# A change to a kernel

A Trainium2 kernel in Tile for eight cores. Each change is traced through the code before it is run; then its result is given, and at the end why.

## The inputs

From the reference program:

~~~python
D_MODEL = 1024
BATCH = 1
SEQ = 256
DEPTH = 2
N_MIXERS = 2
HEAD_DIM = 64
N_MIX_HEADS = 12
W_MIX = N_MIX_HEADS * HEAD_DIM
N_MEM_HEADS = 4
W_MEM = N_MEM_HEADS * HEAD_DIM
N_MEM = 256
GMLP_CHUNK = 128
MOBA_BLOCK = 256
MOBA_TOPK = 3
MOBA_Q_BLOCK = 64
D_FF = int(math.ceil(8 * D_MODEL / 3 / 256) * 256)
ALPHA = (2.0 * DEPTH) ** 0.25
BETA = (8.0 * DEPTH) ** -0.25
LN_EPS = 1e-5
kernel_name = "hybrid_gmlp_moba_memxattn_deepnorm"
_drawn_inputs = setup_float32
def setup_float32(seed: int = 0) -> dict:
    key = jax.random.key(0)
    ks = jax.random.split(key, 16)
    n_a = (DEPTH + 1) // 2
    n_b = DEPTH // 2
    D = D_MODEL
    nrm = jax.random.normal
    f32 = jnp.float32
    return {
        "x": nrm(ks[0], (BATCH, SEQ, D), f32),
        "mem": nrm(ks[1], (BATCH, N_MEM, D), f32),
        "a_w_in": nrm(ks[2], (n_a, D, 2 * W_MIX + W_MEM), f32) * D ** -0.5,
        "a_ln_v_g": 1.0 + 0.02 * nrm(ks[3], (n_a, W_MIX), f32),
        "a_ln_v_b": 0.02 * nrm(ks[4], (n_a, W_MIX), f32),
        "a_w_s": nrm(ks[5], (n_a, N_MIX_HEADS, GMLP_CHUNK, GMLP_CHUNK), f32) * GMLP_CHUNK ** -0.5,
        "a_b_s": 1.0 + 0.1 * nrm(ks[6], (n_a, N_MIX_HEADS, GMLP_CHUNK), f32),
        "b_w_in": nrm(ks[7], (n_b, D, 3 * W_MIX + W_MEM), f32) * D ** -0.5,
        "w_mem_kv": nrm(ks[8], (DEPTH, D, 2 * W_MEM), f32) * D ** -0.5,
        "w_mix_out": nrm(ks[9], (DEPTH, W_MIX + W_MEM, D), f32) * (W_MIX + W_MEM) ** -0.5 * BETA,
        "ln_mix_g": 1.0 + 0.02 * nrm(ks[10], (DEPTH, D), f32),
        "ln_mix_b": 0.02 * nrm(ks[11], (DEPTH, D), f32),
        "w_ffn_in": nrm(ks[12], (DEPTH, D, 2 * D_FF), f32) * D ** -0.5,
        "w_ffn_out": nrm(ks[13], (DEPTH, D_FF, D), f32) * D_FF ** -0.5 * BETA,
        "ln_ffn_g": 1.0 + 0.02 * nrm(ks[14], (DEPTH, D), f32),
        "ln_ffn_b": 0.02 * nrm(ks[15], (DEPTH, D), f32),
    }
def setup_float32(seed=0):
    import zlib
    import numpy as np
    out = dict(_drawn_inputs(seed))
    spreads = {}
    factors = {'a_ln_v_g': 99.127, 'a_ln_v_b': 97.308, 'a_b_s': 9.893, 'mem': 3.043, 'w_mem_kv': 2.908}
    for name, (base, spread) in spreads.items():
        noise = np.random.default_rng([zlib.crc32(name.encode()), seed]).standard_normal(out[name].shape)
        drawn = base * np.exp(spread * noise) if base else spread * noise
        out[name] = __import__('jax').numpy.asarray(drawn.astype(out[name].dtype))
    for name, factor in factors.items():
        out[name] = (out[name] * factor).astype(out[name].dtype)
    return out
def setup_inputs():
    return {k: jnp.asarray(v).astype(jnp.bfloat16) for k, v in setup_float32(0).items()}
~~~

## The kernel

This version passes the check below.

~~~python
import concourse.bass as bass
from concourse import mybir
BF = mybir.dt.bfloat16
HF = mybir.dt.float16
F32 = mybir.dt.float32
I32 = mybir.dt.int32
AF = mybir.ActivationFunctionType
OP = mybir.AluOpType
AX = mybir.AxisListType
D = 1024
KT = 8
W_MIX = 768
D_FF = 2816
FF = 352
ALPHA = 4.0 ** 0.25
EPS = 1e-5
BIG = -1.0e30
FT = [(0, 128), (128, 128), (256, 96)]
def input_shard_spec():
    return {"w_ffn_out": (None, ("core_a", "core_b", "hbm"), None)}
ENG = mybir.EngineType
ORDER = """
tA:2 tB tA vA pad:2 tB w_pr:2 vA tB vA w_pr:2 w_fg0 wfA:5 vB:3 w_fg0 vA:2 tM0:2 vB w_fg0 tM1 vA vB w_fg0 w_mo0 w_fu0 vB w_fu0 tM1 vs q cg q km cg sg
w_fu0 km mv pad sg m1 mv m1 m0 w_fu0 lp:2 cg w_fo1:2 m1 u m0 m1 sg u m1 m0 u:2 w_fo1 wfA m0 cg wfA:4 cg sg u w_fg1 cg g1:2 w_fg1 m1:2 m0:4 g0:3 m0:2
wfA:4 g0 g1 w_fg1:2 m1:2 c0 g0:2 c0 m1 g1:2 wfA:2 lA0 w_fo0:2 xA0 g1 lA0 c0 lA0 wfB lA0:4 ms lA0 wfB:3 lB0 fA0 lA0:2 c0 w_fo0 w_fu1:4 xB0 lA0 fA0:2
lB0:5 w_b:3 lA0:5 fA0:4 lB0:5 w_b lB0:4 fA0:5 fB0:3 lB0 fA0:2 fB0:2 w_b fB0 w_b fB0:2 fA0:14 fB0:10 w_b w_mk:2 w_mo1 fA0:2 c1 fB0:9 lA1 c1:2 lA1:2 c1
wfB cb fB0:2 xA1 fB0 cb lA1 wfB mk lA1:2 cb lA1 mw cb lA1:5 mk aA:2 mw lA1:4 aA:8 lB1 xB1 aA wfA aA:2 wfA:2 aA:2 wfA:2 aA:3 lB1:3 aA lB1 aA:3 lB1 aA:2
lB1 aA lB1 aA lB1:5 aB:2 aA lB1:2 aB:5 lB1 aB:15 aA:4 aB aA wfA:12 aA:2 wfA:5 aA:3 aB:6 wfA:8 aB:2 wfA:6 lA2 aB:2 xA2 aB lA2 wfB:5 aB lA2:2 aB:2 lA2:3
fA1:3 lB2 lA2:7 fA1 xB2 fA1 lA2:2 lB2:8 fA1:3 lB2 fA1:6 lB2:4 fB1:4 lB2:2 fB1:2 fA1:4 fB1:2 fA1:7 fB1:3 fA1:3 fB1:7 fA1:2 fB1:12 lA3:4 wfB:12 lB3
lA3:2 lB3:3 lA3:7 lB3:2 lA3:3 wfA:7 lA3:2 lB3:12 lA3 lB3
"""
class Recorder:
    def __init__(self, eng, box):
        self.eng, self.box = eng, box
    def __getattr__(self, name):
        f = getattr(self.eng, name)
        def call(*a, **k):
            r = f(*a, **k)
            if hasattr(r, "ins"):
                self.box[0] = r
            return r
        return call
def advance(g, n):
    for _ in range(n):
        if next(g, StopIteration) is StopIteration:
            return
def drain(g):
    for _ in g:
        pass
def kernel(tc, ins, outs):
    nc = tc.nc
    with tc.sbuf_pool(name="const", bufs=1) as cp, tc.sbuf_pool(name="wts", bufs=1) as wp, \
            tc.sbuf_pool(name="act", bufs=1) as ap, tc.sbuf_pool(name="tmp", bufs=2) as tp, \
            tc.psum_pool(name="psA", bufs=4) as pA, tc.psum_pool(name="psO", bufs=2) as pO, \
            tc.psum_pool(name="psY", bufs=1) as pY, \
            tc.manual_schedule(engines={ENG.PE, ENG.DVE, ENG.Activation, ENG.Pool, ENG.SP}):
        body(tc, nc, ins, outs[0], cp, wp, ap, tp, pA, pO, pY)
def body(tc, nc, ins, out, cp, wp, ap, tp, pA, pO, pY):
    groups = [list(range(8))]
    box = [None]
    sp, act, V, g = nc.sync, Recorder(nc.scalar, box), Recorder(nc.vector, box), nc.gpsimd
    mm = Recorder(nc.tensor, box).matmul
    def wk(ap_):
        return ap_.rearrange("(k p) c -> p k c", p=128)
    def copy_act(o, i, scale=1.0):
        return act.activation(o, i, AF.Copy, scale=scale)
    def bankA(dt=F32, cols=512):
        return pA.tile([128, cols], dt, name="a")
    ybank = [pY.tile([128, 512], F32, name=f"y{h}") for h in range(2)]
    xT = ap.tile([128, KT, 256], BF, name="xT")
    memT = ap.tile([128, KT, 256], BF, name="memT")
    xP = ap.tile([128, 2, D], BF, name="xP")
    memP = ap.tile([128, 2, D], BF, name="memP")
    sp.dma_start(out=xP[:, 0, :], in_=ins["x"][0][0:128, :])
    sp.dma_start(out=xP[:, 1, :], in_=ins["x"][0][128:256, :])
    pq = nc.scalar.partition_id()
    hq = pq // 2
    idn = cp.tile([128, 128], BF, name="idn")
    idh = cp.tile([128, 128], HF, name="idh")
    onesf = cp.tile([128, 128], BF, name="ones")
    onesm = cp.tile([128, 128], BF, name="onesm")
    mskQ = cp.tile([128, 128], BF, name="mskQ")
    mskK = cp.tile([128, 128], BF, name="mskK")
    tril = cp.tile([128, 128], BF, name="tril")
    sel = cp.tile([128, 16], BF, name="sel")
    V.memset(onesf[:], 1.0)
    V.memset(onesm[:], 1.0 / D)
    V.memset(mskQ[:], 0.0)
    V.memset(mskK[:], 0.0)
    g.affine_select(out=idn[:], in_=onesf[:], compare_op=OP.is_equal, fill=0.0, base=0, pattern=[[-1, 128]], channel_multiplier=1)
    g.affine_select(out=tril[:], in_=onesf[:], compare_op=OP.is_ge, fill=0.0, base=0, pattern=[[1, 128]], channel_multiplier=-1)
    pid = sp.partition_id()
    hp = pid // 2
    a_in = wk(ins["a_w_in"][0])
    b_in = wk(ins["b_w_in"][0])
    Wv0 = wp.tile([128, KT, 96], BF, name="Wv0")
    Wu0 = wp.tile([128, KT, 96], BF, name="Wu0")
    Wq0 = wp.tile([128, KT, 64], BF, name="Wq0")
    Wkm = [wp.tile([128, KT, 64], BF, name=f"Wkm{l}") for l in range(2)]
    Wvm = [wp.tile([128, KT, 32], BF, name=f"Wvm{l}") for l in range(2)]
    ws = wp.tile([128, 2, 128], BF, name="ws")
    bs = wp.tile([128, 2, 128], BF, name="bs")
    lvg = wp.tile([128, 96], BF, name="lvg")
    lvbB = wp.tile([128, 96], BF, name="lvbB")
    prow = wp.tile([128, 128], BF, name="prow")
    V.memset(bs[:], 0.0)
    V.memset(lvg[:], 0.0)
    V.memset(prow[64:128, :], 0.0)
    Wmo = [wp.tile([128, D], BF, name=f"Wmo{l}") for l in range(2)]
    Wg = [wp.tile([128, KT, FF], BF, name=f"Wfg{l}") for l in range(2)]
    Wu = [wp.tile([128, KT, FF], BF, name=f"Wfu{l}") for l in range(2)]
    Wo = [wp.tile([128, 3, D], BF, name=f"Wo{l}") for l in range(2)]
    W1 = wp.tile([128, KT, 480], BF, name="W1")
    Wq1, Wk1, Wv1, Wqm1 = W1[:, :, 0:128], W1[:, :, 128:256], W1[:, :, 256:352], W1[:, :, 352:480]
    wkv = [wk(ins["w_mem_kv"][l]) for l in range(2)]
    nc.scalar.dma_start(out=Wv0[:, :, 0:64], in_=a_in[:, :, bass.ds(pq * 64 + 768, 64)])
    nc.scalar.dma_start(out=Wv0[:, :, 64:96], in_=a_in[:, :, bass.ds(pq * 32 + 1280, 32)])
    nc.scalar.dma_start(out=Wq0[:], in_=a_in[:, :, bass.ds(hq * 64 + 1536, 64)])
    nc.scalar.dma_start(out=Wkm[0][:], in_=wkv[0][:, :, bass.ds(hq * 64, 64)])
    for h in range(2):
        sp.dma_start(out=memP[:, h, :], in_=ins["mem"][0][h * 128:h * 128 + 128, :])
    sp.dma_start(out=Wu0[:, :, 0:64], in_=a_in[:, :, bass.ds(pid * 64, 64)])
    sp.dma_start(out=Wu0[:, :, 64:96], in_=a_in[:, :, bass.ds(pid * 32 + 512, 32)])
    sp.dma_start(out=Wvm[0][:], in_=wkv[0][:, :, bass.ds(pid * 32 + 256, 32)])
    def load_mo(l):
        w = ins["w_mix_out"][l]
        return [sp.dma_start(out=Wmo[l][0:64, :], in_=w[bass.ds(pid * 64, 64), :]),
                sp.dma_start(out=Wmo[l][64:96, :], in_=w[bass.ds(pid * 32 + 512, 32), :]),
                sp.dma_start(out=Wmo[l][96:128, :], in_=w[bass.ds(pid * 32 + 768, 32), :])]
    def load_fi(l, k0):
        w = wk(ins["w_ffn_in"][l])
        return [sp.dma_start(out=Wg[l][:, k0:k0 + 4, :], in_=w[:, k0:k0 + 4, bass.ds(pid * FF, FF)]),
                sp.dma_start(out=Wu[l][:, k0:k0 + 4, :], in_=w[:, k0:k0 + 4, bass.ds(pid * FF + D_FF, FF)])]
    def load_fo(l):
        w2 = ins["w_ffn_out"][l]
        return [sp.dma_start(out=Wo[l][0:rn, i, :], in_=w2[r0:r0 + rn, :]) for i, (r0, rn) in enumerate(FT)]
    def ld(dst, src):
        return [sp.dma_start(out=dst, in_=src)]
    fi = [wk(ins["w_ffn_in"][l]) for l in range(2)]
    def fg(l, k0):
        return ld(Wg[l][:, k0:k0 + 2, :], fi[l][:, k0:k0 + 2, bass.ds(pid * FF, FF)])
    def fu(l, k0):
        return ld(Wu[l][:, k0:k0 + 2, :], fi[l][:, k0:k0 + 2, bass.ds(pid * FF + D_FF, FF)])
    def fo(l, i):
        r0, rn = FT[i]
        return ld(Wo[l][0:rn, i, :], ins["w_ffn_out"][l][r0:r0 + rn, :])
    def bw(dst, c0, n):
        return ld(dst, b_in[:, :, bass.ds(c0, n)])
    later = dict(
        pr=[lambda i=i, nm=nm: ld(prow[16 * i:16 * i + 16, :], ins[nm].rearrange("l (k p) -> (l k) p", p=128))
            for i, nm in enumerate(["ln_mix_g", "ln_mix_b", "ln_ffn_g", "ln_ffn_b"])],
        mo0=[lambda: load_mo(0)],
        fg0=[lambda k=k: fg(0, k) for k in (0, 2, 4, 6)],
        fu0=[lambda k=k: fu(0, k) for k in (0, 2, 4, 6)],
        fo0=[lambda i=i: fo(0, i) for i in range(3)],
        b=[lambda: bw(Wq1[:, :, 0:64], pid * 64, 64),
           lambda: bw(Wq1[:, :, 64:128], hp * 64 + 512, 64),
           lambda: bw(Wqm1[:, :, 64:128], hp * 64 + 2304, 64),
           lambda: bw(Wk1[:, :, 0:64], pid * 64 + 768, 64),
           lambda: bw(Wk1[:, :, 64:128], hp * 64 + 1280, 64),
           lambda: bw(Wv1[:, :, 0:64], pid * 64 + 1536, 64),
           lambda: bw(Wv1[:, :, 64:96], pid * 32 + 2048, 32)],
        mk=[lambda: ld(Wkm[1][:], wkv[1][:, :, bass.ds(hp * 64, 64)]),
            lambda: ld(Wvm[1][:], wkv[1][:, :, bass.ds(pid * 32 + 256, 32)])],
        mo1=[lambda: load_mo(1)],
        fg1=[lambda k=k: fg(1, k) for k in (0, 2, 4, 6)],
        fu1=[lambda k=k: fu(1, k) for k in (0, 2, 4, 6)],
        fo1=[lambda i=i: fo(1, i) for i in range(3)])
    def weights_gen(group):
        for f in later[group]:
            for d in f():
                tc.add_manual_dep(d.ins, box[0].ins.name, mybir.DependencyInfo(mybir.DependencyClass.Sync, mybir.DependencyReason.DATA), reason="weights in the order of their use")
            yield
    Vx = ap.tile([128, 2, 4, 33], BF, name="Vx")
    Vmx = ap.tile([128, 2, 2, 33], BF, name="Vmx")
    V.memset(Vx[:], 1.0)
    V.memset(Vmx[:], 1.0)
    nc.scalar.preload_act_table_set("exp_and_others")
    V.tensor_copy(idh[:], idn[:])
    with nc.allow_low_precision("0/1 selector"):
        V.tensor_reduce(out=sel[:], in_=idn[:].rearrange("p (r q) -> p q r", r=8), axis=AX.X, op=OP.add)
    prm = cp.tile([128, 4, 2, 8], F32, name="prm")
    gbt = cp.tile([128, 2, 2, 8, 2], HF, name="gbt")
    gsc = cp.tile([128, 4, 2, 8], F32, name="gsc")
    st_own = ap.tile([128, 2, 2], F32, name="st_own")
    st_all = ap.tile([128, 8, 2, 2], F32, name="st_all")
    NST = 4
    pb = [[ap.tile([128, D], BF, name=f"pb{s}{h}") for h in range(2)] for s in range(NST)]
    rc = [[ap.tile([128, D], BF, name=f"rc{s}{h}") for h in range(2)] for s in range(NST)]
    xs = [[ap.tile([128, 8, 16], HF, name=f"xs{s}{h}") for h in range(2)] for s in range(NST)]
    xg = [[ap.tile([128, 8, 8, 16], HF, name=f"xg{s}{h}") for h in range(2)] for s in range(NST - 1)]
    fin = [ap.tile([128, D], BF, name=f"fin{h}") for h in range(2)]
    xa = [[ap.tile([128, 8, 16], HF, name=f"xa{s}{h}") for h in range(2)] for s in range(NST)]
    Dsel = cp.tile([128, 2, 8], F32, name="Dsel")
    cgb = cp.tile([128, 2], F32, name="cgb")
    V.tensor_reduce(out=Dsel[:], in_=idn[:, 0:64].rearrange("p (a l k) -> p l k a", a=4, l=2), axis=AX.X, op=OP.add)
    V.tensor_reduce(out=cgb[:], in_=idn[:, 0:64].rearrange("p (t i q) -> p i t q", t=2, i=2), axis=AX.XY, op=OP.add)
    V.tensor_scalar(out=cgb[:, 0:1], in0=cgb[:, 0:1], scalar1=-0.375 * ALPHA, scalar2=None, op0=OP.mult)
    V.tensor_scalar(out=cgb[:, 1:2], in0=cgb[:, 1:2], scalar1=ALPHA, scalar2=None, op0=OP.mult)
    mrow = [[ap.tile([128, 8, 16], HF, name=f"mrow{s}{h}") for h in range(2)] for s in range(NST)]
    for r in mrow[1:]:
        for t in r:
            V.memset(t[:], 0.0)
    sto = [[ap.tile([128, 24], F32, name=f"sto{s}{h}") for h in range(2)] for s in range(NST - 1)]
    sta = [[ap.tile([128, 8, 24], F32, name=f"sta{s}{h}") for h in range(2)] for s in range(NST - 1)]
    for r in sto:
        for t in r:
            V.memset(t[:], 0.0)
    shared = [st_all[:], fin[0][:], fin[1][:]] + [t[:] for l in (rc, xg, sta) for r in l for t in r]
    with tc.collective(replica_groups=groups, shared_outs=shared, sems=2 + 5 * NST - 2 + NST - 1 + 1) as cc:
        sems = list(cc.sems)
        pa = g.partition_id()
        ha = pa // 2
        g.dma_start(out=ws[:, 0, :], in_=ins["a_w_s"][0][bass.ds(pa, 1)].rearrange("g t s -> (g t) s"))
        g.dma_start(out=ws[:, 1, :], in_=ins["a_w_s"][0][bass.ds(ha + 8, 1)].rearrange("g t s -> (g t) s"))
        g.dma_start(out=bs[0:1, 0, :], in_=ins["a_b_s"][0][bass.ds(pa, 1), :])
        g.dma_start(out=bs[0:1, 1, :], in_=ins["a_b_s"][0][bass.ds(ha + 8, 1), :])
        for t, nm, p in ((lvg, "a_ln_v_g", 1), (lvbB, "a_ln_v_b", 128)):
            for c0, n, off in ((0, 64, pa * 64), (64, 32, pa * 32 + 512)):
                g.dma_start(out=t[0:p, c0:c0 + n], in_=ins[nm][:, bass.ds(off, n)].to_broadcast([p, n]))
        def gather(dst, src, pat, rearr=False):
            s = sems.pop(0)
            kw = dict(rearrange=pat) if rearr else dict(repeat=pat)
            inc = cc.remote_dma_broadcast_einops(dst, src, remote_sem=s, **kw)
            cc.wait_inc(s, inc, acquire=[dst])
        def rsqrt_gen(v, shape, tag, res, dst=None, V=V):
            y0 = tp.tile(shape, I32, name="y0" + tag)
            V.tensor_scalar(out=y0[:], in0=v.bitcast(I32), scalar1=-0.5, scalar2=float(0x5F3759DF), op0=OP.mult, op1=OP.add)
            yield
            yf = y0[:].bitcast(F32)
            t = tp.tile(shape, F32, name="t" + tag)
            V.tensor_tensor(out=t[:], in0=v, in1=yf, op=OP.mult)
            yield
            w = tp.tile(shape, F32, name="w" + tag)
            V.tensor_tensor(out=w[:], in0=t[:], in1=yf, op=OP.mult)
            yield
            q = tp.tile(shape, F32, name="q" + tag)
            V.scalar_tensor_tensor(out=q[:], in0=w[:], scalar=-10.0 / 3.0, in1=w[:], op0=OP.add, op1=OP.mult)
            yield
            if dst is None:
                dst = tp.tile(shape, F32, name="r" + tag)[:]
            V.scalar_tensor_tensor(out=dst, in0=q[:], scalar=5.0, in1=yf, op0=OP.add, op1=OP.mult)
            res.append(dst)
            yield
        def evac_gen(s, h, o, scale):
            dst = pb[s][h]
            V.tensor_scalar(out=dst[:, 0:512], in0=o[0][:], scalar1=scale, scalar2=None, op0=OP.mult)
            yield
            e = copy_act(dst[:, 512:1024], o[1][:], scale)
            gather(rc[s][h][:], dst[:], "R (S p) f -> S (R p) f", rearr=True)
            yield
        def mix_out(l, h, mixT):
            o = [pO.tile([128, 512], F32, name="o") for _ in range(2)]
            for n in range(2):
                mm(o[n][:], mixT[:], Wmo[l][:, n * 512:n * 512 + 512], start=True, stop=True)
            return o
        def ln_gen(s, h, typ, l):
            last = s + 1 == NST
            gi = gsc[:, typ, l, :].unsqueeze(2).to_broadcast([128, 8, 16])
            y = ybank[h][:, 0:128].rearrange("p (k t) -> p k t", k=8)
            st = ybank[h][:, 128:160].rearrange("p (a t) -> p a t", a=2)
            mm(y, idn[:], xa[s][h][:], start=True, stop=False)
            if s:
                mm(y, prow[:], mrow[s][h][:], start=False, stop=False)
            for k in range(KT):
                mm(y[:, k, :], rc[s][h][:, k * 128:k * 128 + 128], sel[:], start=False, stop=(k == KT - 1))
            yield
            yb = tp.tile([128, 8, 2, 16], BF, name="yb")
            copy_act(yb[:, :, 0, :], y)
            yield
            act.activation(yb[:, :, 1, :], y, AF.Square)
            yield
            for k in range(KT):
                mm(st, onesm[:], yb[:, k, :, :], start=(k == 0), stop=(k == KT - 1))
            yield
            msq = tp.tile([128, 16], F32, name="msq")
            act.activation(msq[:], st[:, 0, :], AF.Square)
            yield
            if last:
                me = tp.tile([128, 16], F32, name="me")
                copy_act(me[:], st[:, 0, :])
            else:
                copy_act(sto[s][h][0:1, 16:24].bitcast(HF), st[0:1, 0, :])
            yield
            v = tp.tile([128, 16], F32, name="v")
            V.scalar_tensor_tensor(out=v[:], in0=st[:, 1, :], scalar=EPS, in1=msq[:], op0=OP.add, op1=OP.subtract)
            yield
            if last:
                d = tp.tile([128, 8, 16], F32, name="d")
                V.tensor_tensor(out=d[:], in0=y, in1=me[:].unsqueeze(1).to_broadcast([128, 8, 16]), op=OP.subtract)
                yield
                dg = tp.tile([128, 8, 16], F32, name="dgl")
                V.tensor_tensor(out=dg[:], in0=d[:], in1=gi, op=OP.mult)
                yield
            res = []
            r = tp.tile([128, 16], F32, name="rr")[:] if last else sto[s][h][:, 0:16]
            yield from rsqrt_gen(v[:], [128, 16], "l", res, r)
            rb = r.unsqueeze(1).to_broadcast([128, 8, 16])
            if last:
                z = tp.tile([128, 8, 16], F32, name="z")
                V.tensor_tensor(out=z[:], in0=dg[:], in1=rb, op=OP.mult)
                yield
                V.tensor_tensor(out=xs[s][h][:], in0=z[:], in1=prm[:, typ + 1, l, :].unsqueeze(2).to_broadcast([128, 8, 16]), op=OP.add)
                yield
                pt = bankA(HF, D)
                for k in range(KT):
                    nc.tensor.transpose(pt[0:16, k * 128:k * 128 + 128], xs[s][h][:, k, :], idh[:])
                yield
                ot = ap.tile([16, D], BF, name=f"ot{h}")
                copy_act(ot[:, 0:512], pt[0:16, 0:512])
                yield
                V.tensor_copy(ot[:, 512:1024], pt[0:16, 512:1024])
                gather(fin[h][:], ot[:], "R t f -> S (R t) f")
                sp.dma_start(out=out[0, h * 128:h * 128 + 128, :], in_=fin[h][:])
            else:
                V.scalar_tensor_tensor(out=sto[s][h][32:33, 16:24].bitcast(HF), in0=v[32:33, :], scalar=0.140625, in1=r[32:33, :], op0=OP.mult, op1=OP.mult)
                gather(sta[s][h][:], sto[s][h][:], "R p f -> S p R f")
                yield
                V.scalar_tensor_tensor(out=xa[s + 1][h][:], in0=xs[s][h][:], scalar=ALPHA, in1=rb, op0=OP.mult, op1=OP.mult)
                yield
                p0 = 16 * typ
                mr = tp.tile([128, 16], F32, name="mr")
                V.scalar_tensor_tensor(out=mr[p0:p0 + 32, :], in0=st[p0:p0 + 32, 0, :], scalar=cgb[p0:p0 + 32, 0:1], in1=r[p0:p0 + 32, :], op0=OP.mult, op1=OP.mult)
                yield
                V.scalar_tensor_tensor(out=mrow[s + 1][h][p0:p0 + 32], in0=mr[p0:p0 + 32, :].unsqueeze(1).to_broadcast([32, 8, 16]), scalar=cgb[p0:p0 + 32, 1:2], in1=Dsel[p0:p0 + 32, l, :].unsqueeze(2).to_broadcast([32, 8, 16]), op0=OP.add, op1=OP.mult)
            yield
        def xs_gen(s, h, typ, l):
            y = ybank[h][:, 0:128].rearrange("p (k t) -> p k t", k=8)
            V.tensor_tensor(out=xs[s][h][:], in0=y, in1=gsc[:, typ, l, :].unsqueeze(2).to_broadcast([128, 8, 16]), op=OP.mult)
            gather(xg[s][h][:], xs[s][h][:], "R p k t -> S p R k t")
            yield
        def r_of(s, h):
            return sta[s][h][:, :, 0:16]
        def ms_of(s, h):
            return sta[s][h][:, :, 16:24].bitcast(HF)
        def r_col(s, h, c, tag):
            jk = tp.tile([128, 8, 16], F32, name="jr")
            o = tp.tile([128, 1], F32, name="rc" + tag)
            V.scalar_tensor_tensor(out=jk[:], in0=idn[:].rearrange("p (r t) -> p r t", r=8), scalar=c, in1=r_of(s, h), op0=OP.mult, op1=OP.mult, accum_out=o[:])
            return o
        def neg_max_diag(sap, tag):
            m = tp.tile([128, 1], F32, name="m" + tag)
            V.tensor_reduce(out=m[:], in_=sap, axis=AX.X, op=OP.max, negate=True)
            yield
            dg = tp.tile([128, 128], BF, name="dg" + tag)
            V.tensor_scalar(out=dg[:], in0=idn[:], scalar1=m[:], scalar2=None, op0=OP.mult)
            return dg
        gv = [ap.tile([128, 96], F32, name=f"gv{h}") for h in range(2)]
        def fill_gen(h):
            while True:
                mm(ybank[h][:, 320:448], onesf[:], onesm[:], start=True, stop=True)
                yield
        filler = [fill_gen(h) for h in range(2)]
        advance(filler[0], 22)
        pv = nc.vector.partition_id()
        def tr_gen(dst, src, h):
            pt = bankA(BF, D)
            for k in range(KT):
                nc.tensor.transpose(pt[:, k * 128:k * 128 + 128], src[:, h, k * 128:k * 128 + 128], idn[:])
            yield
            dv, pv_ = dst[:, :, h * 128:h * 128 + 128], pt[:].rearrange("p (k t) -> p k t", k=8)
            V.tensor_copy(dv, pv_)
            yield
            if dst is xT:
                V.tensor_scalar(out=xa[0][h][:], in0=xT[:, :, bass.ds(pv * 16 + h * 128, 16)], scalar1=ALPHA, scalar2=None, op0=OP.mult)
                yield
        def v_gen(h):
            ps = bankA()
            v = ps[:, 0:96]
            for k in range(KT):
                mm(v, xT[:, k, h * 128:h * 128 + 128], Wv0[:, k, :], start=(k == 0), stop=(k == KT - 1))
            yield
            jk = tp.tile([128, 96], F32, name="jk")
            yield from gelu2(gv[h][:], v, [128, 96], "v", st_own[:, h, 0:1])
            yield
            act.activation(jk[:], gv[h][:], AF.Square, accum_out=st_own[:, h, 1:2])
            yield
        def vs_gen():
            gather(st_all[:], st_own[:], "R p h f -> S p R h f")
            yield
        def gelu2(dst, u, shape, tag, acc=None):
            uq = tp.tile(shape, F32, name="uq" + tag)
            act.activation(uq[:], u, AF.Square)
            yield
            ui = tp.tile(shape, F32, name="ui" + tag)
            V.scalar_tensor_tensor(out=ui[:], in0=uq[:], scalar=1.0 / 0.044715, in1=u, op0=OP.add, op1=OP.mult)
            yield
            ut = tp.tile(shape, F32, name="ut" + tag)
            act.activation(ut[:], ui[:], AF.Tanh, scale=0.044715 * 0.7978845608028654)
            yield
            kw = {} if acc is None else dict(accum_out=acc)
            V.scalar_tensor_tensor(out=dst, in0=ut[:], scalar=1.0, in1=u, op0=OP.add, op1=OP.mult, **kw)
        def mask_gen():
            g.affine_select(out=mskQ[:], in_=mskQ[:], compare_op=OP.is_ge, fill=BIG, base=0, pattern=[[-1, 128]], channel_multiplier=1)
            g.affine_select(out=mskK[:], in_=mskK[:], compare_op=OP.is_ge, fill=BIG, base=0, pattern=[[1, 128]], channel_multiplier=-1)
            yield
        KmT = [ap.tile([128, 256], HF, name=f"KmT{l}") for l in range(2)]
        V.memset(KmT[0][64:128, :], 0.0)
        def memk_gen(l):
            ps = bankA()
            p0 = 64 * l
            for k in range(KT):
                mm(ps[p0:p0 + 64, 0:256], Wkm[l][:, k, :], memT[:, k, :], start=(k == 0), stop=(k == KT - 1))
            yield
            V.tensor_copy(KmT[l][p0:p0 + 64, :], ps[p0:p0 + 64, 0:256])
            yield
        def memv_gen(l):
            ps = bankA()
            for j in range(2):
                for k in range(KT):
                    mm(ps[:, j * 32:j * 32 + 32], memT[:, k, j * 128:j * 128 + 128], Wvm[l][:, k, :], start=(k == 0), stop=(k == KT - 1))
            yield
            V.tensor_copy(Vmx[:, l, :, 0:32], ps[:, 0:64].rearrange("p (a b) -> p a b", a=2))
            yield
        qT0 = ap.tile([128, 256], HF, name="qT0")
        V.memset(qT0[64:128, :], 0.0)
        def q_gen():
            ps = bankA()
            for k in range(KT):
                mm(ps[0:64, 0:256], Wq0[:, k, :], xT[:, k, :], start=(k == 0), stop=(k == KT - 1))
            yield
            V.tensor_copy(qT0[0:64, :], ps[0:64, 0:256])
            yield
        mixT = [[ap.tile([128, 128], BF, name=f"mixT{l}{h}") for h in range(2)] for l in range(2)]
        def mem_gen(h):
            sq = bankA()
            mm(sq[:, 0:256], qT0[:, h * 128:h * 128 + 128], KmT[0][:], start=True, stop=True)
            yield
            dg = yield from neg_max_diag(sq[:, 0:256], "m")
            yield
            sk = bankA()
            for j in range(2):
                mm(sk[:, j * 128:j * 128 + 128], KmT[0][:, j * 128:j * 128 + 128], qT0[:, h * 128:h * 128 + 128], start=(j == 0), stop=False)
            mm(sk[:, 0:256].rearrange("p (j t) -> p j t", j=2), onesf[:], dg[:].unsqueeze(1).to_broadcast([128, 2, 128]), start=False, stop=True)
            yield
            PT = tp.tile([128, 2, 128], BF, name="PTm")
            act.activation(PT[:].rearrange("p a b -> p (a b)"), sk[:, 0:256], AF.Exp, scale=0.125)
            yield
            po = bankA()
            for j in range(2):
                mm(po[:, 0:33], PT[:, j, :], Vmx[:, 0, j, :], start=(j == 0), stop=(j == 1))
            yield
            rcp = tp.tile([128, 1], F32, name="rcpm")
            V.reciprocal(rcp[:], po[:, 32:33])
            yield
            mq = tp.tile([128, 32], BF, name="mqm")
            V.tensor_scalar(out=mq[:], in0=po[:, 0:32], scalar1=rcp[:], scalar2=None, op0=OP.mult)
            yield
            mm(po[96:128, 128:256], mq[:], idn[:], start=True, stop=True)
            yield
            copy_act(mixT[0][h][96:128, :], po[96:128, 128:256])
            yield
        wT = cp.tile([128, 2, 128], BF, name="wT")
        Cg = cp.tile([96, 128], F32, name="Cg")
        gcol = cp.tile([96, 1], F32, name="gcol")
        def const_gen():
            for i in range(2):
                pt = bankA(BF, 1024)
                nc.tensor.transpose(pt[:, 0:128], ws[:, i, :], idn[:])
                yield
                V.tensor_tensor(out=wT[:, i, :], in0=pt[:, 0:128], in1=tril[:], op=OP.mult)
                yield
            psc = bankA()
            for (r0, rn, i) in ((0, 64, 0), (64, 32, 1)):
                mm(psc[r0:r0 + rn, 0:128], lvbB[:, r0:r0 + rn], wT[:, i, :], start=True, stop=False)
                mm(psc[r0:r0 + rn, 0:128], onesf[:, 0:rn], bs[:, i, :], start=False, stop=True)
            mm(psc[0:96, 128:129], lvg[:], onesf[:, 0:1], start=True, stop=True)
            yield
            V.tensor_scalar(out=Cg[:], in0=psc[0:96, 0:128], scalar1=0.5, scalar2=None, op0=OP.mult)
            V.tensor_scalar(out=gcol[:], in0=psc[0:96, 128:129], scalar1=0.5, scalar2=None, op0=OP.mult)
            yield
        uT = ap.tile([96, 256], BF, name="uT")
        def u_gen():
            ps = bankA()
            u = ps[0:96, 0:256]
            for k in range(KT):
                mm(u, Wu0[:, k, :], xT[:, k, :], start=(k == 0), stop=(k == KT - 1))
            yield
            yield from gelu2(uT[:], u, [96, 256], "u")
            yield
        zz = [ap.tile([128, 96], BF, name=f"zv{h}") for h in range(2)]
        def stats_gen():
            def tl(name, dt=F32):
                return tp.tile([128, 2], dt, name=name)
            def ts(o, i, a, b, op0, op1):
                g.tensor_scalar(out=o, in0=i, scalar1=a, scalar2=b, op0=op0, op1=op1)
            def tt(o, a, b, op):
                g.tensor_tensor(out=o, in0=a, in1=b, op=op)
            mean = tp.tile([128, 2, 2], F32, name="mean")
            V.tensor_reduce(out=mean[:], in_=st_all[:].rearrange("p r h f -> p h f r"), axis=AX.X, op=OP.add)
            yield
            mv, e2, m2, vv, tv, wv, w3, qv, q5, rv = (tl(n) for n in ("mv", "e2", "m2", "vv", "tv", "wv", "w3", "qv", "q5", "rv"))
            y0 = tl("y0v", I32)
            yf = y0[:].bitcast(F32)
            ts(mv[:], mean[:, :, 0], 1.0 / W_MIX, None, OP.mult, OP.bypass)
            ts(e2[:], mean[:, :, 1], 1.0 / W_MIX, EPS * 4.0, OP.mult, OP.add)
            tt(m2[:], mv[:], mv[:], OP.mult)
            tt(vv[:], e2[:], m2[:], OP.subtract)
            ts(y0[:], vv[:].bitcast(I32), -0.5, float(0x5F3759DF), OP.mult, OP.add)
            tt(tv[:], vv[:], yf, OP.mult)
            tt(wv[:], tv[:], yf, OP.mult)
            ts(w3[:], wv[:], -10.0 / 3.0, None, OP.add, OP.bypass)
            tt(qv[:], w3[:], wv[:], OP.mult)
            ts(q5[:], qv[:], 5.0, 0.375, OP.add, OP.mult)
            tt(rv[:], q5[:], yf, OP.mult)
            yield
            for h in range(2):
                V.tensor_scalar(out=zz[h][:], in0=gv[h][:], scalar1=mv[:, h:h + 1], scalar2=rv[:, h:h + 1], op0=OP.subtract, op1=OP.mult)
                yield
        def gate_gen(h):
            sv = bankA()
            mm(sv[0:64, 0:128], zz[h][:, 0:64], wT[:, 0, :], start=True, stop=True)
            mm(sv[64:96, 0:128], zz[h][:, 64:96], wT[:, 1, :], start=True, stop=True)
            yield
            gt = tp.tile([96, 128], F32, name="gt")
            V.scalar_tensor_tensor(out=gt[:], in0=sv[0:96, 0:128], scalar=gcol[:], in1=Cg[:], op0=OP.mult, op1=OP.add)
            yield
            V.tensor_tensor(out=mixT[0][h][0:96, :], in0=gt[:], in1=uT[:, h * 128:h * 128 + 128], op=OP.mult)
            yield
            o = mix_out(0, h, mixT[0][h])
            yield
            yield from evac_gen(0, h, o, 1.0)
        def lp_gen():
            pt = bankA(BF, 1024)
            nc.tensor.transpose(pt[:, 0:128], prow[:], idn[:])
            yield
            V.tensor_copy(prm[:].rearrange("p a b c -> p (a b c)"), pt[:, 0:64])
            V.tensor_scalar(out=gsc[:], in0=prm[:], scalar1=0.375, scalar2=None, op0=OP.mult)
            for i in range(2):
                V.tensor_scalar(out=gbt[:, i, :, :, 0], in0=prm[:, 2 * i], scalar1=-0.375, scalar2=None, op0=OP.mult)
                V.tensor_copy(gbt[:, i, :, :, 1], prm[:, 2 * i + 1])
            yield
        crow = [cp.tile([128, 2 * FF], HF, name=f"crow{l}") for l in range(2)]
        crb = cp.tile([128, 480], HF, name="crb")
        for c_ in crow:
            V.memset(c_[:], 0.0)
        def pad_gen():
            def zero(t, n):
                act.activation(t, onesf[:, 0:1].to_broadcast([128, n]), AF.Copy, scale=0.0)
            zero(crb[:], 480)
            yield
            zero(qz[:].rearrange("p h i t -> p (h i t)"), 512)
            yield
            act.activation(KmT[1][0:64, :], onesf[0:64, 0:1].to_broadcast([64, 256]), AF.Copy, scale=0.0)
            act.activation(Wqm1[:, :, 0:64], onesf[:, 0:64].unsqueeze(1).to_broadcast([128, KT, 64]), AF.Copy, scale=0.0)
            yield
        qz = cp.tile([128, 2, 2, 128], HF, name="qz")
        def rows_of(parts, gb, dst, tag):
            ps = bankA()
            for i, (W, c0, r0) in enumerate(parts):
                for k in range(KT):
                    mm(ps[:, 2 * i:2 * i + 2], W[:, k, c0:c0 + 128], gb[:, k, :], start=(i == 0 and k == 0), stop=(i + 1 == len(parts) and k == KT - 1))
            yield
            n = len(parts)
            cc = cp.tile([128, n, 64], HF, name="cc" + tag)
            V.memset(cc[:], 0.0)
            V.tensor_copy(cc[:].rearrange("p i (a b) -> p i a b", b=32)[:, :, :, 0], ps[:, 0:2 * n].rearrange("p (i c) -> p i c", c=2))
            yield
            pr = bankA(HF, D)
            for i, (W, c0, r0) in enumerate(parts):
                nc.tensor.transpose(pr[0:64, r0:r0 + 128], cc[:, i, :], idh[:])
            yield
            w = parts[-1][2] + 128
            copy_act(dst[0:64, 0:w], pr[0:64, 0:w])
            yield
        def crow_gen(l):
            return rows_of([(W, c0, j * FF + c0) for j, W in enumerate((Wg[l], Wu[l])) for c0 in (0, 128, FF - 128)], gbt[:, 0, l], crow[l], f"f{l}")
        def crb_gen():
            return rows_of([(W1, c0, c0) for c0 in (0, 128, 224, 352)], gbt[:, 1, 0], crb, "b")
        def ffn_gen(l, h):
            s = 2 * l
            src = xg[s][h]
            ms, r = ms_of(s, h), r_of(s, h)
            hT = tp.tile([128, 3, 128], BF, name="hT")
            G, U = bankA(), bankA()
            for ps, W in ((G, Wg[l]), (U, Wu[l])):
                for i, (c0, cn) in enumerate(FT):
                    for k in range(KT):
                        mm(ps[0:cn, i * 128:i * 128 + 128], W[:, k, c0:c0 + cn], src[:, :, k, :], start=(i == 0 and k == 0), stop=False)
                    yield
            for j, ps in ((1, U), (0, G)):
                for i in (2, 0, 1):
                    c0, cn = FT[i]
                    mm(ps[0:cn, i * 128:i * 128 + 128], crow[l][:, j * FF + c0:j * FF + c0 + cn], ms, start=False, stop=(i == 1))
                yield
            t1 = tp.tile([128, 3, 128], F32, name="t1")
            th = tp.tile([128, 3, 128], F32, name="th")
            gu = tp.tile([128, 3, 128], F32, name="gu")
            us = tp.tile([128, 3, 128], F32, name="us")
            def ps_(t, i):
                return t[0:FT[i][1], i * 128:i * 128 + 128]
            def f_us(i):
                copy_act(us[0:FT[i][1], i, :], ps_(U, i))
            def f_th(i):
                act.activation(th[0:FT[i][1], i, :], t1[0:FT[i][1], i, :], AF.Tanh, scale=0.5)
            def f_t1(i):
                n = FT[i][1]
                V.tensor_tensor(out=t1[0:n, i, :].rearrange("p (r t) -> p r t", r=8), in0=ps_(G, i).rearrange("p (r t) -> p r t", r=8), in1=r[0:n], op=OP.mult)
            def f_gu(i):
                n = FT[i][1]
                V.tensor_tensor(out=gu[0:n, i, :], in0=ps_(G, i), in1=us[0:n, i, :], op=OP.mult)
            def f_h(i):
                n = FT[i][1]
                V.scalar_tensor_tensor(out=hT[0:n, i, :], in0=th[0:n, i, :], scalar=1.0, in1=gu[0:n, i, :], op0=OP.add, op1=OP.mult)
            o = [pO.tile([128, 512], F32, name="o") for _ in range(2)]
            def f_o(i):
                c0, cn = FT[i]
                for n in range(2):
                    mm(o[n][:], hT[0:cn, i, :], Wo[l][0:cn, i, n * 512:n * 512 + 512], start=(i == 0), stop=(i == 2))
            for f, i in ((f_us, 0), (f_t1, 0), (f_th, 0), (f_us, 1), (f_t1, 1), (f_gu, 0), (f_th, 1), (f_h, 0), (f_us, 2),
                         (f_t1, 2), (f_o, 0), (f_gu, 1), (f_th, 2), (f_h, 1), (f_gu, 2), (f_o, 1), (f_h, 2), (f_o, 2)):
                f(i)
                yield
            c = r_col(s, h, 0.5 ** 0.5, "f")
            yield
            c2 = tp.tile([128, 1], F32, name="c2")
            V.tensor_tensor(out=c2[:], in0=c[:], in1=c[:], op=OP.mult)
            yield
            yield from evac_gen(2 * l + 1, h, o, c2[:])
        KsT = ap.tile([128, 256], HF, name="KsT")
        def attn_gen(h):
            src, ms, r = xg[1][h], ms_of(1, h), r_of(1, h)
            nk = (h + 1) * 128
            nh = h + 1
            t1, t2 = bankA(), bankA()
            proj = ((t1[:, 0:128], Wq1, 0, 128), (t1[:, 256:384], Wqm1, 352, 128), (t1[:, 128:256], Wk1, 128, 128))
            for ps, W, c0, n in proj:
                for k in range(KT):
                    mm(ps, W[:, k, :], src[:, :, k, :], start=(k == 0 and W is Wq1), stop=False)
                yield
            xc = tp.tile([128, KT, 128], HF, name="xc")
            V.tensor_copy(xc[:].rearrange("p k (r t) -> p k r t", r=8), src[:].rearrange("p r k t -> p k r t"))
            yield
            for k in range(KT):
                mm(t2[:, 0:96], xc[:, k, :], Wv1[:, k, :], start=(k == 0), stop=False)
            yield
            msc = tp.tile([128, 128], HF, name="msc")
            copy_act(msc[:].rearrange("p (r t) -> p r t", r=8), ms)
            yield
            for ps, W, c0, n in proj:
                mm(ps, crb[:, c0:c0 + n], ms, start=False, stop=(W is Wk1))
            yield
            qmT = tp.tile([128, 128], HF, name="qmT")
            for p0, p1, dst, ps in ((0, 128, qmT[:], proj[1][0]), (64, 128, qz[:, h, 1, :], proj[0][0]), (0, 128, KsT[:, h * 128:h * 128 + 128], proj[2][0]), (0, 64, qz[:, h, 0, :], proj[0][0])):
                V.tensor_tensor(out=dst[p0:p1, :].rearrange("p (r t) -> p r t", r=8), in0=ps[p0:p1, :].rearrange("p (r t) -> p r t", r=8), in1=r[p0:p1], op=OP.mult)
                yield
            bank = (ybank[h], bankA(), bankA())
            nm, dgs, P = [None] * 3, [None] * 3, [None] * 3
            def a_s(i, ps, c0):
                if i == 2:
                    mm(ps[:, 0:256], qmT[:], KmT[1][:], start=True, stop=True)
                else:
                    mm(ps[:, c0:c0 + nk], qz[:, h, i, :], KsT[:, 0:nk], start=True, stop=False)
                    mm(ps[:, c0 + nk - 128:c0 + nk], idn[:], mskQ[:], start=False, stop=True)
            def a_max(i, ps, c0):
                nm[i] = tp.tile([128, 1], F32, name=f"nm{i}")
                V.tensor_reduce(out=nm[i][:], in_=ps[:, c0:c0 + (nk if i < 2 else 256)], axis=AX.X, op=OP.max, negate=True)
            def a_dg(i):
                dgs[i] = tp.tile([128, 128], BF, name=f"dg{i}")
                V.tensor_scalar(out=dgs[i][:], in0=idn[:], scalar1=nm[i][:], scalar2=None, op0=OP.mult)
            def a_sk(i, ps, c0):
                K, q = (KsT, qz[:, h, i, :]) if i < 2 else (KmT[1], qmT[:])
                nj = nh if i < 2 else 2
                for j in range(nj):
                    mm(ps[:, c0 + j * 128:c0 + j * 128 + 128], K[:, j * 128:j * 128 + 128], q, start=(j == 0), stop=False)
                if i < 2:
                    mm(ps[:, c0 + h * 128:c0 + h * 128 + 128], idn[:], mskK[:], start=False, stop=False)
                mm(ps[:, c0:c0 + nj * 128].rearrange("p (j t) -> p j t", j=nj), onesf[:], dgs[i][:].unsqueeze(1).to_broadcast([128, nj, 128]), start=False, stop=True)
            def a_exp(i, ps, c0):
                n = nk if i < 2 else 256
                P[i] = tp.tile([128, 256], BF, name=f"PT{i}")
                act.activation(P[i][:, 0:n], ps[:, c0:c0 + n], AF.Exp, scale=0.125)
            for i in (2, 1, 0):
                a_s(i, bank[i], 0)
                yield
                a_max(i, bank[i], 0)
                yield
            for i in (2, 1, 0):
                a_dg(i)
                yield
            mm(t2[:, 0:96], msc[:], crb[:, 256:352], start=False, stop=True)
            yield
            rcv = r_col(1, h, 1.0, "a")
            yield
            act.activation(Vx[:, h, 0:3, 0:32], t2[:, 0:96].rearrange("p (a b) -> p a b", a=3), AF.Copy, scale=rcv[:])
            yield
            bank = (ybank[h], bankA(), bankA())
            for i in (2, 1, 0):
                a_sk(i, bank[i], 0)
                yield
                a_exp(i, bank[i], 0)
                yield
            po = bankA()
            for j in range(2):
                mm(po[:, 99:132], P[2][:, j * 128:j * 128 + 128], Vmx[:, 1, j, :], start=(j == 0), stop=(j == 1))
            for j in range(nh):
                mm(po[:, 0:66], P[0][:, j * 128:j * 128 + 128], Vx[:, j, 0:2, :], start=(j == 0), stop=(j == nh - 1))
            for j in range(nh):
                mm(po[:, 66:99], P[1][:, j * 128:j * 128 + 128], Vx[:, j, 2, :], start=(j == 0), stop=(j == nh - 1))
            yield
            pg = po[:, 0:132].rearrange("p (a b) -> p a b", a=4)
            rcp = tp.tile([128, 4], F32, name="rcp")
            V.reciprocal(rcp[:], pg[:, :, 32])
            yield
            mq = tp.tile([128, 4, 32], BF, name="mq")
            V.tensor_tensor(out=mq[:], in0=pg[:, :, 0:32], in1=rcp[:].unsqueeze(2).to_broadcast([128, 4, 32]), op=OP.mult)
            yield
            pt = bankA(BF, 1024)
            nc.tensor.transpose(pt[:, 0:128], mq[:].rearrange("p a b -> p (a b)"), idn[:])
            yield
            copy_act(mixT[1][h][:], pt[:, 0:128])
            yield
            o = mix_out(1, h, mixT[1][h])
            yield
            yield from evac_gen(2, h, o, 1.0)
        gens = {}
        def run(order):
            for step in order.split():
                name, _, n = step.partition(":")
                if n == "*":
                    drain(gens[name])
                else:
                    advance(gens[name], int(n or 1))
        gens.update(tA=tr_gen(xT, xP, 0), tB=tr_gen(xT, xP, 1), tM0=tr_gen(memT, memP, 0), tM1=tr_gen(memT, memP, 1),
                    vA=v_gen(0), vB=v_gen(1), km=memk_gen(0), mv=memv_gen(0), q=q_gen(), vs=vs_gen(), cg=const_gen(), ms=mask_gen(),
                    m0=mem_gen(0), m1=mem_gen(1), u=u_gen(),
                    sg=stats_gen(), g0=gate_gen(0))
        gens.update(lp=lp_gen(), g1=gate_gen(1),
            lA0=ln_gen(0, 0, 0, 0), lB0=ln_gen(0, 1, 0, 0), fA0=ffn_gen(0, 0), fB0=ffn_gen(0, 1),
            lA1=ln_gen(1, 0, 2, 0), lB1=ln_gen(1, 1, 2, 0), aA=attn_gen(0), aB=attn_gen(1),
            lA2=ln_gen(2, 0, 0, 1), lB2=ln_gen(2, 1, 0, 1), fA1=ffn_gen(1, 0), fB1=ffn_gen(1, 1),
            lA3=ln_gen(3, 0, 2, 1), lB3=ln_gen(3, 1, 2, 1),
            xA0=xs_gen(0, 0, 0, 0), xB0=xs_gen(0, 1, 0, 0), xA1=xs_gen(1, 0, 2, 0), xB1=xs_gen(1, 1, 2, 0), xA2=xs_gen(2, 0, 0, 1), xB2=xs_gen(2, 1, 0, 1),
            **{"w_" + n: weights_gen(n) for n in later},
            wfA=filler[0], wfB=filler[1], pad=pad_gen(), c0=crow_gen(0), c1=crow_gen(1), cb=crb_gen(), mk=memk_gen(1), mw=memv_gen(1))
        run(ORDER)
        del gens["wfA"], gens["wfB"]
        for g_ in gens.values():
            drain(g_)
~~~

## The check

Each version is built for the chip and then run in the instruction-level simulator with its race detector on. The run must end, and the outputs must be finite and agree with the reference within bounds. A version can fail by a data race, a semaphore race, a deadlock, NaN or inf, wrong values, a read of memory that it has not written, or a refusal by the build. The simulator fills memory that was never written with NaN and refuses most reads of bytes that still belong to an earlier tile. Tile gives a tile its slot at its first write; tiles of one tag take their slots in the order in which the code first writes them, while other ready work may be reordered; a deadlock over slots is found when the kernel is built.

## Change 1, to the kernel above

~~~diff
--- before.py
+++ after.py
@@ -20,14 +20,14 @@
     return {"w_ffn_out": (None, ("core_a", "core_b", "hbm"), None)}
 ENG = mybir.EngineType
 ORDER = """
-tA:2 tB tA vA pad:2 tB w_pr:2 vA tB vA w_pr:2 w_fg0 wfA:5 vB:3 w_fg0 vA:2 tM0:2 vB w_fg0 tM1 vA vB w_fg0 w_mo0 w_fu0 vB w_fu0 tM1 vs q cg q km cg sg
-w_fu0 km mv pad sg m1 mv m1 m0 w_fu0 lp:2 cg w_fo1:2 m1 u m0 m1 sg u m1 m0 u:2 w_fo1 wfA m0 cg wfA:4 cg sg u w_fg1 cg g1:2 w_fg1 m1:2 m0:4 g0:3 m0:2
-wfA:4 g0 g1 w_fg1:2 m1:2 c0 g0:2 c0 m1 g1:2 wfA:2 lA0 w_fo0:2 xA0 g1 lA0 c0 lA0 wfB lA0:4 ms lA0 wfB:3 lB0 fA0 lA0:2 c0 w_fo0 w_fu1:4 xB0 lA0 fA0:2
-lB0:5 w_b:3 lA0:5 fA0:4 lB0:5 w_b lB0:4 fA0:5 fB0:3 lB0 fA0:2 fB0:2 w_b fB0 w_b fB0:2 fA0:14 fB0:10 w_b w_mk:2 w_mo1 fA0:2 c1 fB0:9 lA1 c1:2 lA1:2 c1
-wfB cb fB0:2 xA1 fB0 cb lA1 wfB mk lA1:2 cb lA1 mw cb lA1:5 mk aA:2 mw lA1:4 aA:8 lB1 xB1 aA wfA aA:2 wfA:2 aA:2 wfA:2 aA:3 lB1:3 aA lB1 aA:3 lB1 aA:2
-lB1 aA lB1 aA lB1:5 aB:2 aA lB1:2 aB:5 lB1 aB:15 aA:4 aB aA wfA:12 aA:2 wfA:5 aA:3 aB:6 wfA:8 aB:2 wfA:6 lA2 aB:2 xA2 aB lA2 wfB:5 aB lA2:2 aB:2 lA2:3
-fA1:3 lB2 lA2:7 fA1 xB2 fA1 lA2:2 lB2:8 fA1:3 lB2 fA1:6 lB2:4 fB1:4 lB2:2 fB1:2 fA1:4 fB1:2 fA1:7 fB1:3 fA1:3 fB1:7 fA1:2 fB1:12 lA3:4 wfB:12 lB3
-lA3:2 lB3:3 lA3:7 lB3:2 lA3:3 wfA:7 lA3:2 lB3:12 lA3 lB3
+tA:2 tB w_fg0 vA pad tB w_fg0:2 tB vA vB vA:3 vB tM0 vA vB w_fg0 tM0 vB tM1 w_pr:3 vB:2 w_pr tM1 q w_mo0 km pad vs q km cg w_fu0:2 m1 cg:2 sg m1 m0 sg
+mv:2 pad cg:2 w_fu0 m1 w_fu0 m0 m1 m0:2 w_mo1 cg lp u m1 lp sg m0:2 u m1 w_mk m0 g0 m1 sg u:2 g0 m1:3 w_mk w_fo0:2 m0:3 u g0 g1:2 g0:2 c0 g1 g0 g1
+c0:2 g1:2 lA0 c0 mk xA0 lA0 lB0 w_fo0 lA0:2 mk lB0 mw lA0:2 xB0 fA0 lA0:2 fA0 ms mw w_b:2 lA0 lB0 w_b lB0:2 lA0:4 w_b lB0:4 fA0:3 lB0 w_b lB0 fA0:3
+w_b:2 fA0:6 fB0:3 w_fg1 fA0:3 lB0:4 fB0:2 lB0 fA0:9 w_fg1 fA0:2 lA0:3 fB0:2 fA0:2 fB0 cb fB0:14 lA1 fB0:3 xA1 fB0:2 cb lA1:5 fB0:3 cb:2 lA1:7 aA:4 lB1
+lA1 aA lA1:2 aA:2 xB1 aA lB1:3 aA:2 lB1 aA:3 lB1:2 aA:3 lB1 aA aB:2 lB1 aA:2 w_fg1:2 lB1 aA:2 aB w_fo1 lB1 aA:2 lB1 w_fo1 aA lB1 aB w_fo1 w_fu1 lB1:3
+w_fu1:2 aA:3 aB:4 w_fu1 aB:14 aA:5 aB wfA:12 aA aB aA aB:2 aA aB:2 tA aA:2 aB:4 c1 aB lA2 aB:2 xA2 c1 aB lA2 c1 lA2 aB lA2 fA1 lA2:5 fA1 lB2 c1 lA2:4
+fA1:2 xB2 fA1 lB2:3 lA2:3 lB2:8 fA1:6 fB1:2 lB2:3 fA1 fB1 fA1 fB1 fA1:2 lB2 fB1:3 fA1:3 fB1 fA1:10 fB1:10 fA1:2 wfA:10 fB1:10 lA3 fB1:2 lA3:2 wfB:9
+lA3:6 wfB:10 lB3:6 lA3:8 lB3:2 lA3 lB3:8 wfA:18 lB3:2 lA3 lB3
 """
 class Recorder:
     def __init__(self, eng, box):
~~~

### Trace

1. The diff has one hunk, the `ORDER` string. No tile, shape, tag, semaphore count or instruction body changes. What moves:
   - Row 1: `tA`, `tB`, `tM0`, `tM1`, `vA`, `vB`, `q`, `km` and the first weights (banks of tag "a", `xT`, `memT`, `xa[0][h]`).
   - Row 2: `cg`, `m0`, `m1`, `u`, `lp`, `sg`, `g0`, `g1` (tags "a" and "o"), with `w_mo1` and `w_mk` brought forward.
   - Rows 3 and 4: `lA0`, `lB0`, `fA0`, `fB0`, `c0`, `mk`, `mw`, `cb`.
   - Rows 5 to 8: `aA`, `aB`, `c1`, `lA2`, `fA1`, `fB1`, `lA3` and the fillers. A lone `tA` sits in row 6, between `aB:2` and `aA:2`.

2. The mechanism: `advance(gens[name], int(n or 1))` emits instructions in the order of the string, and `body` runs under `tc.manual_schedule` for all five engines. A dependency therefore points from a reader to whatever was written earlier in this order. Moving a generator step past a consumer removes the read-after-write edge. Each moved producer needs its consumer checked.

3. Row 1, slots of tag "a" (4 bufs). `tA:2` opens and closes a bank. `tB` opens one, `vA` a second, and the second `tB` closes its bank. `vB` opens, then `vA:3` reaches step 5 and closes. `tM0`, `tM1`, `q` and `km` follow with at most three open. Does `vs` gather before its statistics are written? `vA` has 1+1+3+1 = 6 steps and `vB` 1+1+1+1+2 = 6, so both `accum_out` writes to `st_own` precede `vs`. This closes.

4. Row 2, slots. When `u` first opens, the open banks are those of `m1` (sk), `m0` (sk), `lp` and `u`: exactly four, since the preceding `cg` was step 6 and read `psc`. The next `m1` is step 5, whose Exp frees sk. Later, when `g0` opens, the open banks are `u`, `m0` po, `m1` po and `g0`: four again. `g0` step 2 is reached with no fifth bank first written. No slot cycle shows here.

5. Row 2, data. `lp` reads `prow`; `w_pr:3` and `w_pr` give all four loads in row 1. `g0` step 1 reads `zz[0]`, written by the third `sg` step; three `sg` entries precede it. `g0` step 3 reads `uT`, whose fifth `u` step comes before it through `u`, `u`, `u:2`, `u`. `c0` reads `Wg[0]` and `Wu[0]`: `w_fg0` counts 1+2+1 = 4 and `w_fu0` 2+1+1 = 4. `g0` step 4 uses tag "o" with 2 bufs; `g1` step 4 comes after `g0` step 6 in the string, so the slots are freed. These close.

6. `tr_gen` for `xT` has three emitting steps: transposes, `V.tensor_copy(dv, pv_)`, and under `if dst is xT:` the line `V.tensor_scalar(out=xa[0][h][:], in0=xT[...], scalar1=ALPHA, ...)`. Which string entries reach step 3? For h = 1: `tB`, `tB`, `tB` in row 1, so `xa[0][1]` is written there. For h = 0 only `tA:2` stands in row 1; rows 2 to 5 hold no `tA`. The old string had `tA:2 tB tA`, which reached step 3 at once.

7. Who else could write `xa[0][0]`? The other writer form is `V.scalar_tensor_tensor(out=xa[s + 1][h][:], ...)` in `ln_gen`, with s = 0, 1, 2, so it writes stages 1, 2 and 3 only. No memset covers `xa`: the loops of memsets cover `mrow[1:]`, `sto` and `crow`. The tiles carry distinct names `xa{s}{h}` in `ap` with bufs=1, so no alias fills them. The only producer of `xa[0][0]` is the third `tA` step.

8. Who reads it first? `lA0=ln_gen(0, 0, 0, 0)`; its first step issues `mm(y, idn[:], xa[s][h][:], start=True, stop=False)` with s = 0, h = 0. In the new string the first `lA0` is in row 3, after `c0:2 g1:2`. The `tA` that writes the operand is in row 6, long after `lA0`, `xA0`, `fA0`, `lA1` and the start of `aA`. The matmul thus reads 128 × 8 × 16 fp16 values that nothing has written.

9. Could the late write still land before the read by reordering? Under Tile's access tracking the later write stands behind the earlier read as write-after-read, so the order is fixed the wrong way round. The vector queue is also strict FIFO by the Trainium skill's tensor engine page, and the late `tA` sits behind vector work such as `aA`'s that needs `xg[1][0]`, itself derived from this `ln_gen`. No schedule puts the value in place.

10. What would the effect be? Memory never written holds NaN in the simulator; a matmul on it puts NaN into `ybank[0]`, and `xs`, `sto` and everything after would inherit it. The read itself comes first, however, and is of a tile with no write before it, which also has no slot at that point. The unwritten read is met before any NaN output.

11. Remaining places, briefly. `w_b` counts 2+1+1+1+2 = 7 before `cb`. `w_fg1` counts 1+1+2 = 4 and `w_fu1` 1+2+1 = 4 before `c1`. `c1` has four steps before `fA1` step 7. `ms` precedes `aA`, and `mk` and `mw` follow `w_mk`. `w_fo0` counts 2+1 = 3 before `fA0` reaches `f_o`. No second lost producer appears among these.

12. Weighing: the slot counts and the other moved producers hold in the parts traced. The third `tA` step moved from row 1 to row 6 leaves `lA0` step 1 reading `xa[0][0]` before its only writer, on every schedule. The forecast is a failure by reading never-written memory; a build stop over the slotless tile, or NaN, would be less likely names for the same fault.

Verdict before the run: it reads memory that it has not written, or goes out of bounds (chance of passing: 3 in 100).

### Result

The version read memory that it had not written, or went out of bounds.

~~~text
concourse.bass_interp.WorkerFailure: Worker process crashed during simulation: 1 (exit code 1), 2 (exit code 1), 3 (exit code 1), 4 (exit code 1), 5 (exit code 1), 6 (exit code 1), 7 (exit code 1), 8 (exit code 1)
Worker 1 raised RuntimeError: Attempt to read data for sbuf tensor xa00_220 (id: 78) accessed memory that's uninitialized
(The other workers' errors are in this exception's `raised`, and on stderr.)
~~~

## Trying a fix

Trace steps 6 to 8 found it: the uninitialized sbuf tensor xa00_220 (id: 78) is `xa[0][0]`, and all eight workers exit with code 1 because each runs the same order. The repair has to supply the third `tA` step before the first `lA0`; row 1 is its place, and the late `tA` then has nothing left to emit.

~~~diff
--- before.py
+++ after.py
@@ -21,10 +21,10 @@
 ENG = mybir.EngineType
 ORDER = """
-tA:2 tB w_fg0 vA pad tB w_fg0:2 tB vA vB vA:3 vB tM0 vA vB w_fg0 tM0 vB tM1 w_pr:3 vB:2 w_pr tM1 q w_mo0 km pad vs q km cg w_fu0:2 m1 cg:2 sg m1 m0 sg
+tA:2 tB tA w_fg0 vA pad tB w_fg0:2 tB vA vB vA:3 vB tM0 vA vB w_fg0 tM0 vB tM1 w_pr:3 vB:2 w_pr tM1 q w_mo0 km pad vs q km cg w_fu0:2 m1 cg:2 sg m1 m0 sg
 mv:2 pad cg:2 w_fu0 m1 w_fu0 m0 m1 m0:2 w_mo1 cg lp u m1 lp sg m0:2 u m1 w_mk m0 g0 m1 sg u:2 g0 m1:3 w_mk w_fo0:2 m0:3 u g0 g1:2 g0:2 c0 g1 g0 g1
 c0:2 g1:2 lA0 c0 mk xA0 lA0 lB0 w_fo0 lA0:2 mk lB0 mw lA0:2 xB0 fA0 lA0:2 fA0 ms mw w_b:2 lA0 lB0 w_b lB0:2 lA0:4 w_b lB0:4 fA0:3 lB0 w_b lB0 fA0:3
 w_b:2 fA0:6 fB0:3 w_fg1 fA0:3 lB0:4 fB0:2 lB0 fA0:9 w_fg1 fA0:2 lA0:3 fB0:2 fA0:2 fB0 cb fB0:14 lA1 fB0:3 xA1 fB0:2 cb lA1:5 fB0:3 cb:2 lA1:7 aA:4 lB1
 lA1 aA lA1:2 aA:2 xB1 aA lB1:3 aA:2 lB1 aA:3 lB1:2 aA:3 lB1 aA aB:2 lB1 aA:2 w_fg1:2 lB1 aA:2 aB w_fo1 lB1 aA:2 lB1 w_fo1 aA lB1 aB w_fo1 w_fu1 lB1:3
-w_fu1:2 aA:3 aB:4 w_fu1 aB:14 aA:5 aB wfA:12 aA aB aA aB:2 aA aB:2 tA aA:2 aB:4 c1 aB lA2 aB:2 xA2 c1 aB lA2 c1 lA2 aB lA2 fA1 lA2:5 fA1 lB2 c1 lA2:4
+w_fu1:2 aA:3 aB:4 w_fu1 aB:14 aA:5 aB wfA:12 aA aB aA aB:2 aA aB:2 aA:2 aB:4 c1 aB lA2 aB:2 xA2 c1 aB lA2 c1 lA2 aB lA2 fA1 lA2:5 fA1 lB2 c1 lA2:4
 fA1:2 xB2 fA1 lB2:3 lA2:3 lB2:8 fA1:6 fB1:2 lB2:3 fA1 fB1 fA1 fB1 fA1:2 lB2 fB1:3 fA1:3 fB1 fA1:10 fB1:10 fA1:2 wfA:10 fB1:10 lA3 fB1:2 lA3:2 wfB:9
 lA3:6 wfB:10 lB3:6 lA3:8 lB3:2 lA3 lB3:8 wfA:18 lB3:2 lA3 lB3
~~~

The scaling of `xT` into `xa[0][0]` now follows its copy and precedes `lA0`, as `xa[0][1]` already does. It opens no bank and changes no semaphore count; the first `w_fg0` load merely waits for this vector instruction. In the counts of the string `sta`, `rc` and the weights are filled before their readers. A hidden slot cycle among the interleaved `aA` and `aB` banks is the remaining, small risk. Chance of passing: 92 in 100.

The patched version passed the check.

The pass confirms that the third `tA` step ahead of the first `lA0` removes the fault (simulator only, not run on a chip). It cures the fault: `xa[0][0]` now has its value before its reader, and the rest of the reordering stays. The patch gives up only the late place of that step. `tB` already reaches its third step in row 1, so no other place needs mending.

## Why change 1 failed

The rule is that of step 2: under `tc.manual_schedule` a reader depends only on writes emitted before it, so every producer step must come before its first reader. The original string was protected by `tA:2 tB tA`.

A chip would be harmed too (not run): the matmul would add leftover SBUF bytes in place of the scaled residual of the first token half, and the late write comes after `y` has been consumed.

The trace in hindsight. Steps 6 to 8 decided it, and they hold. The result settles the doubt in steps 10 and 12: the build did not stop over the missing first write; the program ran in the simulator, and the read was refused before any NaN was reported. That remark about a build stop rested on a guess. Step 11 named no second lost producer, and the patched version, which moves only the `tA` step, passed.

To carry over. When a change reorders a string that advances generators, count each generator's steps up to its last write, including steps under a condition such as `if dst is xT:`, and check that the count is reached before the first reader of what that step writes.
